# A change to a kernel

A Trainium2 kernel in raw Bass. Each change is traced through the code before it is run; then its result is given, and at the end why.

## The inputs

From the reference program:

~~~python
D_MODEL = 1024
BATCH = 1
SEQ = 512
DEPTH = 1
HG_HEADS = 8
HG_DK = 128
HG_DV = D_MODEL // HG_HEADS
HG_KWIDTH = HG_HEADS * HG_DK
HG_VWIDTH = HG_HEADS * HG_DV
HG_CHUNK = 64
AT_Q_HEADS = 16
AT_KV_HEADS = 4
AT_HEAD_DIM = D_MODEL // AT_Q_HEADS
AT_GROUP = AT_Q_HEADS // AT_KV_HEADS
WINDOW = 128
AT_BLOCK = WINDOW
AT_QWIDTH = AT_Q_HEADS * AT_HEAD_DIM
AT_KVWIDTH = AT_KV_HEADS * AT_HEAD_DIM
N_EXPERTS = 32
TOP_K = 4
D_FF_EXPERT = D_MODEL
SWIGLU_LIMIT = 7.0
SWIGLU_ALPHA = 1.702
MOE_BLOCK = 128
NORM_EPS = 1e-5
IN_SIZES = (HG_KWIDTH, HG_KWIDTH, HG_KWIDTH, HG_VWIDTH, HG_VWIDTH, AT_QWIDTH, AT_KVWIDTH, AT_KVWIDTH, D_MODEL, D_MODEL)
IN_WIDTH = sum(IN_SIZES)
IN_SPLITS = tuple(int(c) for c in np.cumsum(IN_SIZES)[:-1])
kernel_name = 'hybrid_hgrn2_swa_moe_encoder_block'
_drawn_inputs = setup_inputs
def setup_inputs(seed: int = 0) -> dict:
    key = jax.random.key(seed)
    ks = jax.random.split(key, 16)
    f32 = jnp.float32
    def nrm(k, shape, scale):
        return scale * jax.random.normal(k, shape, f32)
    x = jax.random.normal(ks[0], (BATCH, SEQ, D_MODEL), f32)
    norm_mix_gain = 1.0 + nrm(ks[1], (DEPTH, D_MODEL), 0.01)
    w_in = nrm(ks[2], (DEPTH, D_MODEL, IN_WIDTH), D_MODEL ** -0.5)
    hg_lb_fwd = nrm(ks[3], (DEPTH + 1, HG_KWIDTH), 0.1)
    hg_lb_bwd = nrm(ks[4], (DEPTH + 1, HG_KWIDTH), 0.1)
    hg_norm_gain = 1.0 + nrm(ks[5], (DEPTH, HG_DV), 0.01)
    attn_sink = nrm(ks[6], (DEPTH, AT_Q_HEADS), 0.5)
    w_out = nrm(ks[7], (DEPTH, D_MODEL, D_MODEL), D_MODEL ** -0.5)
    norm_ffn_gain = 1.0 + nrm(ks[8], (DEPTH, D_MODEL), 0.01)
    w_router = nrm(ks[9], (DEPTH, D_MODEL, N_EXPERTS), D_MODEL ** -0.5)
    b_router = nrm(ks[10], (DEPTH, N_EXPERTS), 0.01)
    w_up_gate = nrm(ks[11], (DEPTH, N_EXPERTS, D_MODEL, 2 * D_FF_EXPERT), D_MODEL ** -0.5)
    b_up_gate = nrm(ks[12], (DEPTH, N_EXPERTS, 2 * D_FF_EXPERT), 0.01)
    w_down = nrm(ks[13], (DEPTH, N_EXPERTS, D_FF_EXPERT, D_MODEL), D_FF_EXPERT ** -0.5)
    b_down = nrm(ks[14], (DEPTH, N_EXPERTS, D_MODEL), 0.01)
    final_norm_gain = 1.0 + nrm(ks[15], (D_MODEL,), 0.01)
    return {'x': x, 'norm_mix_gain': norm_mix_gain, 'w_in': w_in, 'hg_lb_fwd': hg_lb_fwd,
            'hg_lb_bwd': hg_lb_bwd, 'hg_norm_gain': hg_norm_gain, 'attn_sink': attn_sink,
            'w_out': w_out, 'norm_ffn_gain': norm_ffn_gain, 'w_router': w_router,
            'b_router': b_router, 'w_up_gate': w_up_gate, 'b_up_gate': b_up_gate,
            'w_down': w_down, 'b_down': b_down, 'final_norm_gain': final_norm_gain}
def setup_inputs(seed=0):
    import zlib
    import numpy as np
    out = dict(_drawn_inputs(seed))
    spreads = {}
    factors = {'hg_lb_fwd': 3.345,
     'hg_lb_bwd': 3.364,
     'hg_norm_gain': 2.938,
     'b_up_gate': 8.0,
     'b_down': 8.0,
     'final_norm_gain': 5.719}
    for name, (base, spread) in spreads.items():
        noise = np.random.default_rng([zlib.crc32(name.encode()), seed]).standard_normal(out[name].shape)
        drawn = base * np.exp(spread * noise) if base else spread * noise
        out[name] = __import__('jax').numpy.asarray(drawn.astype(out[name].dtype))
    for name, factor in factors.items():
        out[name] = (out[name] * factor).astype(out[name].dtype)
    return out
~~~

## The kernel

This version passes the check below. Parts that the changes do not touch are left out, as marked.

~~~python
from contextlib import ExitStack
import numpy as np
import concourse.bass as bass
from concourse import mybir
F32, F32R, BF16 = mybir.dt.float32, mybir.dt.float32r, mybir.dt.bfloat16
I32, U32 = mybir.dt.int32, mybir.dt.uint32
ALU, ACT, AX = mybir.AluOpType, mybir.ActivationFunctionType, mybir.AxisListType
P = 128
T, D = 512, 1024
NT, KD = T // P, D // P
NH = 8
CH = 64
NCH = T // CH
QH, KVH, DH = 16, 4, 64
# ... lines 15 to 43 left out
    same = (i[None] // CH) == (s // CH)
# ... lines 45 to 63 left out
def build(nc, x, norm_mix_gain, w_in, hg_lb_fwd, hg_lb_bwd, hg_norm_gain, attn_sink, w_out,
# ... lines 65 to 69 left out
    yd = nc.dram_tensor("yd", [TOPK * T, D], F32, kind="Internal").ap()
    BASE = 16512
    at = [BASE]
    def sb(name, shape, dt=F32):
        size = int(np.prod(shape[1:])) * (2 if dt == BF16 else 4)
        t = nc.alloc_sbuf_tensor_at(name, shape, dt, offset=at[0])
        at[0] += -(-size // 32) * 32
        return t
# ... lines 78 to 87 left out
    xnH = sb("xnH", [P, KD, T], F32R)
    xnL = sb("xnL", [P, KD, T], F32R)
# ... lines 90 to 97 left out
    thF = sb("thF", [P, T]); thB = sb("thB", [P, T])
    qp = sb("qp", [P, T])
    fF = sb("fF", [P, T]); fB = sb("fB", [P, T])
    kF = sb("kF", [P, T]); kB = sb("kB", [P, T])
    qdF = sb("qdF", [P, T]); qdB = sb("qdB", [P, T])
    kiF = sb("kiF", [P, T]); kiB = sb("kiB", [P, T])
# ... lines 104 to 112 stand in the diff
    kdup = sb("kdup", [P, KVH, T])
    kcur = sb("kcur", [P, T])
    av = sb("av", [P, NT, KVH * DH])
    vcur = sb("vcur", [P, NT, DH])
    sbuf_s = sb("sbuf_s", [P, 2, 3 * P])
    sbuf_p = sb("sbuf_p", [P, 2, 3 * P])
    pTs = sb("pTs", [P, 2, 3, P])
# ... lines 120 to 127 left out
    at[0] = front_work
    xt = sb("xt", [P, NT, D])
    junk = sb("junk", [P, D])
    at[0] = small_top
# ... lines 132 to 135 left out
    at[0] = max(moe_w_top, front_w_top)
    at[0] = max(at[0], front_work)
# ... lines 138 to 153 left out
    at[0] = mid_top - 3 * D * 4
    ovf = sb("ovf", [P, 4, NE * (NB - 1)])
    at[0] = moe_work
    rT = sb("rT", [P, KD, T])
    at[0] = mid_top
# ... lines 159 to 180 left out
    at[0] = moe_work + 8192
# ... lines 182 to 184 left out
    at[0] = moe_work
# ... lines 186 to 192 left out
    at[0] = small_top + 4 * 2 * FF * 4
    braw = sb("braw", [3 * NE, 3 * D])
    assert at[0] <= small_top + RAW * 2 * FF * 4
    at[0] = small_top
# ... lines 197 to 199 left out
    nc_psum = nc.alloc_psum_tensor("psum", [P, 8 * 512], F32)
    bank = [nc_psum[:, i * 512:(i + 1) * 512] for i in range(8)]
    def sem(name):
        return nc.alloc_semaphore(name)
    def sems(name, n):
        return [sem(f"{name}{i}") for i in range(n)]
    ident = cst[:, K_ID:K_TF]
    eps = cst[:, K_EPS:K_EPS + 1]
    gain_mix = [vecs[:, R_NG + k:R_NG + k + 1] for k in range(KD)]
    def mm3(ps, lh, ll, rh, rl, start, stop):
        nc.tensor.matmul(ps, lh, rh, start=start, stop=False)
        nc.tensor.matmul(ps, lh, rl, start=False, stop=False)
        return nc.tensor.matmul(ps, ll, rh, start=False, stop=stop)
    id_in, eps_in, cst_in, vec_in, bc_in = sem("id_in"), sem("eps_in"), sem("cst_in"), sem("vec_in"), sem("bc_in")
    x_in = sems("x_in", NT)
    fraw_in, wraw_in = sems("fraw_in", 4), sems("wraw_in", RAW)
    kdup_in = sem("kdup_in")
    sq0, sd0, rs0, xn0 = sem("sq0"), sem("sd0"), sem("rs0"), sem("xn0")
    xt_done, xh_done, xl_done = sem("xt_done"), sem("xh_done"), sem("xl_done")
    vecT_done, vec_ready, lb_step, lb_exp = sem("vecT_done"), sem("vec_ready"), sem("lb_step"), sem("lb_exp")
    zeroed = sem("zeroed")
    w_hi, w_lo, proj_done = sem("w_hi"), sem("w_lo"), sem("proj_done")
    kd_ready, av_ready = sem("kd_ready"), sem("av_ready")
    th_ready, f_ready, k_ready, ln_ready, cum_ready = sem("th_ready"), sem("f_ready"), sem("k_ready"), sem("ln_ready"), sem("cum_ready")
# ... lines 224 to 234 stand in the diff
    sq1, sd1, rs1, xr_ready, x2_out = sem("sq1"), sem("sd1"), sem("rs1"), sem("xr_ready"), sems("x2_out", 2)
    b_in, b_step = sem("b_in"), sem("b_step")
    mi_ready, rT_done, rT_ready, wr_in, lg_done, r_step, rexp_ready = sem("mi_ready"), sem("rT_done"), sem("rT_ready"), sem("wr_in"), sem("lg_done"), sem("r_step"), sem("rexp_ready")
    tri_ready, mask_ready, pos_done, place_ready = sem("tri_ready"), sem("mask_ready"), sem("pos_done"), sem("place_ready")
    hot_slot_ready, hot_col_ready, hot_col_p_ready, tabT_done, tab_ready = sem("hot_slot_ready"), sem("hot_col_ready"), sem("hot_col_p_ready"), sem("tabT_done"), sem("tab_ready")
    over_ready, over_out = sem("over_ready"), sem("over_out")
    p_hi, p_lo, p_used = sem("p_hi"), sem("p_lo"), sem("p_used")
    sel_ready = sems("sel_ready", 2)
    ix_ready, xg_in, xg_zero = sem("ix_ready"), sem("xg_in"), sem("xg_zero")
    xT_done, xTh_ready, xTl_ready = sem("xT_done"), sem("xTh_ready"), sem("xTl_ready")
    ucl_ready, sg_ready, act_ready = sem("ucl_ready"), sem("sg_ready"), sem("act_ready")
    aT_done, aTh_ready, aTl_ready = sem("aT_done"), sem("aTh_ready"), sem("aTl_ready")
    y_ready, y_out, experts_done = sem("y_ready"), sem("y_out"), sem("experts_done")
    yk_in, yk_edge, acc_step, sq2, sd2, rs2, fs_ready, fin_p_ready, fin_ready, out_done = sems("yk_in", NT - 2), sems("yk_edge", 2 * TOPK), sem("acc_step"), sem("sq2"), sem("sd2"), sem("rs2"), sem("fs_ready"), sem("fin_p_ready"), sem("fin_ready"), sems("out_done", 2)
    nsink_ready, ixs_ready = sem("nsink_ready"), sem("ixs_ready")
    gains_in = sem("gains_in")
    PRE_B, PRE_G = 4, 6
    UNITS = [(n, a) for n in range(NT) for a in range(2)]
    def span(n):
        tiles = [t for t in (n - 1, n, n + 1) if 0 <= t < NT]
        return tiles, (tiles[0] - (n - 1)) * P
    block_cols = [C_AQ, C_FF, C_FB, C_Q, C_V, C_G, C_GA, C_GB]
    w_in_t = w_in.rearrange("(k p) n -> p k n", p=P)
    def at_head(fn, eng):
        fn(0, True, False)
        with eng.Fori(1, NH - 1) as h:
            fn(h, False, False)
        fn(NH - 1, False, True)
    POOL_HOT = tuple(range(NT * TOPK - 3, NT * TOPK))
    def first(i):
        return isinstance(i, int) and i == 0
    def wait_split(eng, k, b):
        eng.wait_ge(p_lo, BODY * k + (b + 1))
    def high(act, k, b):
        act.wait_ge(wraw_in[b % RAW], 16 * BODY // RAW * k + 16 * (b // RAW + 1))
        if not (first(k) and b < SPLIT):
            act.wait_ge(p_used, BODY * k + (b + 1 - SPLIT))
        nc.scalar.activation(wH[:, b % SPLIT, :], wraw[:, b % RAW, :], ACT.Copy).then_inc(p_hi, 1)
    def up_at(i, over=False):
        return (i, 4) if over or first(i) else (i, 0)
# ... lines 275 to 293 left out
    with nc.Block() as block:
        @block.sync
        def _(sp):
# ... lines 297 to 304 left out
            def load_block(slot, col, free):
                src = w_in_t[:, :, bass.ds(col, P)] if not isinstance(col, int) else w_in_t[:, :, col:col + P]
# ... lines 307 to 309 left out
                sp.dma_start(fraw[:, slot, :, :], src).then_inc(fraw_in[slot], 16)
            for b, col in enumerate((C_AK, C_AK + P, C_AV, C_AV + P)):
                load_block(b, col, None)
            sp.dma_start(gainq[:, :], hg_norm_gain.to_broadcast([P, P])).then_inc(bc_in, 16)
            sp.dma_start(sinkb[:, :], attn_sink.to_broadcast([P, QH])).then_inc(bc_in, 16)
# ... lines 315 to 321 left out
            sp.wait_ge(w_lo, PRE_B + 8 * NH)
            sp.wait_ge(proj_done, PRE_G + 8 * NH)
            d_src0 = w_out.rearrange("(q k p) n -> q p k n", p=P, k=2)
            def load_piece(k, b, src):
# ... lines 326 to 329 left out
                sp.dma_start(wraw[:, b % RAW, :] if len(src.shape) == 2 else
                             wraw[:, b % RAW, :].rearrange("p (k n) -> p k n", k=2), src).then_inc(wraw_in[b % RAW], 16)
# ... lines 332 to 340 left out
            sp.wait_ge(mg_ready, NH)
            for j in range(NT):
                sp.dma_start(hres[:, j, :], x[0, j * P:(j + 1) * P, :]).then_inc(h_in, 16)
            sp.dma_start(ngain[:, :], norm_ffn_gain.to_broadcast([P, D])).then_inc(gains_in, 16)
            sp.dma_start(wr[:, :, :], w_router[0].rearrange("(k p) n -> p k n", p=P)).then_inc(wr_in, 16)
            sp.dma_start(brb[:, :], b_router.to_broadcast([P, NE])).then_inc(wr_in, 16)
            sp.dma_start(fgain[:, :], final_norm_gain.rearrange("(a n) -> a n", a=1).to_broadcast([P, D])).then_inc(gains_in, 16)
# ... lines 348 to 392 left out
        def _(pe):
# ... lines 394 to 397 left out
            for k in range(KD):
                for j in range(NT):
                    if k == 0:
                        pe.wait_ge(xn0, j + 1)
                    last = nc.tensor.transpose(bank[k][:, j * P:(j + 1) * P], xt[:, j, k * P:(k + 1) * P], ident)
# ... lines 403 to 413 left out
            def project_tokens(g, j, nblk, ready, bank_sem, bank_n):
                pe.wait_ge(w_lo, ready)
                pe.wait_ge(bank_sem, bank_n)
                ps = bank[g % 2][:, 0:nblk * P].rearrange("p (b n) -> p b n", b=nblk)
                tok = slice(j * P, (j + 1) * P)
                for k in range(KD):
                    last = mm3(ps, xnH[:, k, tok], xnL[:, k, tok], tsH[:, k, 0:nblk, :], tsL[:, k, 0:nblk, :],
                               k == 0, k == KD - 1)
                last.then_inc(proj_done, 1)
            project_cols(0, 0, True, 1, None, None)
# ... lines 424 to 452 stand in the diff
                        for qd, S, has in ((qdF, SF, n > 0), (qdB, SB, n < NCH - 1)):
                            if has:
                                last = nc.tensor.matmul(half, qd[:, tok], S[:, n, :], start=False, stop=True,
                                                        skip_group_check=True)
                last.then_inc(o_done, 1)
            def scores(h, us):
                if us[0] == 0:
                    pe.wait_ge(aq_ready, h + 1)
                    pe.wait_ge(kcur_ready, h + 1)
                for u in us:
                    n, a = UNITS[u]
# ... lines 464 to 470 stand in the diff
                                     kcur[half, tiles[0] * P:(tiles[-1] + 1) * P], start=True, stop=True).then_inc(s_done, 1)
            def turn(h, us):
                for u in us:
                    n, a = UNITS[u]
                    tiles, _ = span(n)
                    pe.wait_ge(p_ready, 8 * h + u + 1)
                    if u >= 2:
                        pe.wait_ge(pT_ready, 8 * h + (u - 1))
                    elif not first(h):
                        pe.wait_ge(kt_ready, 2 * h)
                        pe.wait_ge(sc_ready, 2 * h)
                    for i in range(len(tiles)):
# ... lines 483 to 500 stand in the diff
                if d == 0:
                    pe.wait_ge(pT_ready, 8 * h + 8)
                else:
                    pe.wait_ge(kt_ready, 2 * h + 1)
                for j in range(NT):
                    last = nc.tensor.transpose(bank[2][:, j * P:(j + 1) * P], ki[:, j * P:(j + 1) * P], ident)
# ... lines 507 to 515 stand in the diff
                if is_first:
                    project_cols(0, 0, False, pb + 1, av_ready, 3)
                else:
                    project_cols(0, 0, False, pb + 1, ts_free, 4 * h - 1)
                    updates(h - 1)
                project_cols(1, 1, False, pb + 2, av_ready if is_first else ts_free, 4 if is_first else 4 * h)
                scores(h, (0, 1))
                project_cols(2, 0, False, pb + 3, aq_ready, h + 1)
                if not is_first:
# ... lines 525 to 533 left out
                turn(h, (4, 5))
                scores(h, (6, 7))
                project_tokens(5, 1, 4, pb + 8, q_ready, h + 1)
                attend(h, (4, 5))
                turn(h, (6, 7))
                project_tokens(6, 2, 4, pb + 8, ts_free, 4 * h + 1)
# ... lines 540 to 545 stand in the diff
            output(NH - 1)
            def half_piece(kk, n):
                return slice(kk * D + n * 512, kk * D + (n + 1) * 512)
            for k in range(KD):
                b_ = 2 + k % 6
                if k >= 6:
                    pe.wait_ge(ml_done, k - 5)
                elif k == 0:
                    pe.wait_ge(mg_ready, NH)
                for j in range(NT):
                    last = nc.tensor.transpose(bank[b_][:, j * P:(j + 1) * P], merged[:, j, k * P:(k + 1) * P], ident)
# ... lines 557 to 572 left out
            def turn_rows(j):
                pe.wait_ge(xr_ready, j + 1)
                for half in range(2):
                    if j:
                        pe.wait_ge(rT_ready, 2 * (j - 1) + half + 1)
                    for k in range(4 * half, 4 * half + 4):
                        last = nc.tensor.transpose(bank[half][:, (k % 4) * P:(k % 4 + 1) * P], xr[:, j % 2, k * P:(k + 1) * P], ident)
# ... lines 580 to 604 left out
            for t in range(NT):
                nc.tensor.matmul(bank[6][:, (t + 1) * NE:(NT + 1) * NE], tri[:, 1, :],
                                 msk[:, t:t + 1, :].to_broadcast([P, NT - t, NE]), start=False, stop=False,
                                 skip_group_check=True)
# ... lines 609 to 691 left out
        def _(act):
            A = nc.scalar.activation
            act.wait_ge(lb_step, 2)
            A(lbs[:, 2:4, :], lbs[:, 0:2, :], ACT.Exp).then_inc(lb_exp, 1)
            for j in range(NT):
# ... lines 697 to 699 left out
                A(junk[:, :], xt[:, j, :], ACT.Square, accum_out=stat[:, j:j + 1]).then_inc(sq0, 1)
            for j in range(NT):
# ... lines 702 to 704 left out
                A(stat[:, 8 + j:9 + j], stat[:, j:j + 1], ACT.Sqrt, scale=1.0 / D, bias=eps).then_inc(sd0, 1)
            def split_ws(b, slot, raw_slot, raw_n, used):
# ... lines 707 to 709 left out
                A(wsH[:, slot, :, :], fraw[:, raw_slot, :, :], ACT.Copy).then_inc(w_hi, 1)
            def split_ts(b, col, raw_slot, raw_n, used):
# ... lines 712 to 714 left out
                A(tsH[:, :, col, :], fraw[:, raw_slot, :, :], ACT.Copy).then_inc(w_hi, 1)
            split_ws(0, 0, 0, 16, None)
            split_ws(1, 1, 1, 16, None)
            for k in range(KD):
                act.wait_ge(xt_done, k + 1)
                A(xnH[:, k, :], bank[k], ACT.Copy, scale=gain_mix[k]).then_inc(xh_done, 1)
# ... lines 721 to 728 left out
            def exps(h, us):
                for u in us:
                    tiles, _ = span(UNITS[u][0])
                    w = len(tiles) * P
# ... lines 733 to 735 left out
                    elif not first(h):
                        act.wait_ge(pT_done, 8 * h)
                    a = UNITS[u][1]
                    A(sbuf_p[:, a, 0:w], sbuf_s[:, a, 0:w], ACT.Exp, bias=att[:, 8 + u:9 + u], scale=SCALE,
                      accum_out=att[:, 16 + u:17 + u]).then_inc(p_ready, 1)
            def evac_pT(h, us):
                for u in us:
                    tiles, _ = span(UNITS[u][0])
# ... lines 744 to 752 stand in the diff
                act.wait_ge(proj_done, 8 * h + (PRE_G + 4 + j + 1))
                if j == 0 and not first(h):
                    act.wait_ge(att_step, 2 * h)
                A(tht[:, j, :, :], bank[j % 2][:, P:4 * P].rearrange("p (b n) -> p b n", b=3), ACT.Tanh,
                  scale=0.5).then_inc(tht_ready, 1)
            def table_ahead(func, n):
                A(stat[:, 48 + n:49 + n], eps, func)
            def norm_square(h):
                act.wait_ge(o_done, h + 1)
                A(ogt[:, :, :], bank[6].rearrange("p (j v) -> p j v", j=NT), ACT.Square).then_inc(osq_ready, 1)
            def norm_sqrt(h):
                act.wait_ge(oms_ready, h + 1)
                A(orow[:, 4:8], orow[:, 8:12], ACT.Sqrt, scale=1.0 / P, bias=eps).then_inc(osd_ready, 1)
            def exp_cum(h, d):
                cum, qd, ki = ((thF, qdF, kiF), (thB, qdB, kiB))[d]
                act.wait_ge(cum_ready, 2 * h + d + 1)
                A(qd[:, :], cum[:, :], ACT.Exp).then_inc(ec_ready, 1)
                A(ki[:, :], cum[:, :], ACT.Exp, scale=-1.0).then_inc(ec_ready, 1)
            def evac_kT(h, d):
                act.wait_ge(kT_done, 2 * h + d + 1)
# ... lines 773 to 783 stand in the diff
                    split(h, 0)
                    split(h, 1)
                act.wait_ge(proj_done, pg + 1)
                if not is_first:
                    act.wait_ge(s_done, 8 * h)
                A(aqT[:, :], bank[0], ACT.Copy).then_inc(aq_ready, 1)
                split(h, 2)
                act.wait_ge(proj_done, pg + 2)
                if not is_first:
                    act.wait_ge(ec_ready, 4 * h)
                A(thF[:, :], bank[1], ACT.Tanh, scale=0.5).then_inc(th_ready, 1)
# ... lines 795 to 799 left out
                A(thB[:, :], bank[0], ACT.Tanh, scale=0.5).then_inc(th_ready, 1)
                split(h, 6)
                split(h, 7)
                if not is_first:
# ... lines 804 to 806 left out
                if not is_first:
                    norm_sqrt(h - 1)
                act.wait_ge(proj_done, pg + 4)
                if not is_first:
                    act.wait_ge(qk_ready, 4 * h)
                A(qp[:, :], bank[1], ACT.Tanh, scale=0.5).then_inc(th_ready, 1)
# ... lines 813 to 816 left out
                A(fF[:, :], fF[:, :], ACT.Ln).then_inc(ln_ready, 1)
                A(fB[:, :], fB[:, :], ACT.Ln).then_inc(ln_ready, 1)
                token_gates(h, 0)
                if not is_last:
# ... lines 821 to 823 left out
                if not is_first:
                    act.wait_ge(o_done, h)
# ... lines 826 to 828 left out
                if not is_last:
                    split(h + 1, 1)
                evac_pT(h, (6, 7))
                exp_cum(h, 1)
                act.wait_ge(nm_ready, 8 * h + 8)
# ... lines 834 to 844 stand in the diff
            norm_square(NH - 1)
            norm_sqrt(NH - 1)
            for k in range(KD):
                act.wait_ge(mT_done, k + 1)
                A(mTH[:, k, :], bank[2 + k % 6], ACT.Copy).then_inc(mh_done, 1)
            high(act, 0, 3)
            def second_norm(j):
# ... lines 852 to 855 left out
                A(xr[:, j % 2, :], hres[:, j, :], ACT.Square, accum_out=stat[:, 16 + j:17 + j]).then_inc(sq1, 1)
                act.wait_ge(sq1, j + 1)
                A(stat[:, 24 + j:25 + j], stat[:, 16 + j:17 + j], ACT.Sqrt, scale=1.0 / D, bias=eps).then_inc(sd1, 1)
            def rows_turned(j):
                for half in range(2):
                    act.wait_ge(rT_done, 2 * j + half + 1)
                    A(rT[:, 4 * half:4 * half + 4, j * P:(j + 1) * P],
                      bank[half].rearrange("p (k t) -> p k t", k=4), ACT.Copy).then_inc(rT_ready, 1)
# ... lines 864 to 874 left out
            for j in range(NT):
                A(gst[:, j, 0:4], v8[:, j, 0:4], ACT.Exp, bias=gst[:, j, 4:5], accum_out=gst[:, j, 5:6]).then_inc(rexp_ready, 1)
            def x_high(i, last_up):
                for b_ in range(2):
# ... lines 879 to 881 left out
                    A(xTH[:, 4 * b_:4 * b_ + 4, :], bank[6 + b_][:, 0:4 * BLK].rearrange("p (k s) -> p k s", k=4), ACT.Copy).then_inc(xTh_ready, 1)
# ... lines 883 to 889 left out
            def silu(i, over=False):
# ... lines 891 to 893 left out
                A(sg[0:BLK, :], hu[0:BLK, 0:FF], ACT.Silu, scale=ALPHA).then_inc(sg_ready, 1)
            def y_evac(i, over=False):
# ... lines 896 to 898 left out
                A(ysb[0:BLK, :], ybank[0:BLK, :], ACT.Copy).then_inc(y_ready, 1)
# ... lines 900 to 946 left out
            for j in range(NT):
# ... lines 948 to 950 left out
                A(fin[:, j % 2, :], acc[:, j % 2, :], ACT.Square, accum_out=stat[:, 32 + j:33 + j]).then_inc(sq2, 1)
                act.wait_ge(sq2, j + 1)
                A(stat[:, 40 + j:41 + j], stat[:, 32 + j:33 + j], ACT.Sqrt, scale=1.0 / D, bias=eps).then_inc(sd2, 1)
                if j < NT - 1:
                    act.wait_ge(rs2, j + 1)
                    A(fin[:, j % 2, :], acc[:, j % 2, :], ACT.Copy, scale=stat[:, 44 + j:45 + j]).then_inc(fs_ready, 1)
        @block.vector
        def _(dve):
# ... lines 959 to 974 left out
            V.tensor_tensor(lbs[:, 5, :], lbs[:, 2, :], lbs[:, 3, :], ALU.add).then_inc(lb_step, 1)
# ... lines 976 to 980 left out
            for t, (m, a) in ((fa, (-0.5, 0.5)), (fb_, (0.5, 0.5)), (fn, (0.25, -0.25)), (fk, (-0.25, 0.25))):
                V.tensor_scalar(t[:, :], lbs[:, 7, :], m, a, ALU.mult, ALU.add).then_inc(lb_step, 1)
# ... lines 983 to 1002 left out
            for kt_ in range(2):
                dve.wait_ge(proj_done, kt_ + 1)
                V.tensor_copy(kdup[0:DH, 2 * kt_, :], bank[kt_][0:DH, :]).then_inc(kd_ready, 1)
                V.tensor_copy(kdup[DH:P, 2 * kt_ + 1, :], bank[kt_][DH:P, :]).then_inc(kd_ready, 1)
            split(0, 1)
            for j in range(NT):
# ... lines 1009 to 1026 stand in the diff
                for u in us:
                    n, a = UNITS[u]
                    tiles, c0 = span(n)
                    w = len(tiles) * P
                    dve.wait_ge(s_done, 8 * h + u + 1)
                    if u >= 2:
                        dve.wait_ge(p_ready, 8 * h + (u - 1))
                    elif not first(h):
                        dve.wait_ge(p_ready, 8 * h)
                    V.scalar_tensor_tensor(out=sbuf_s[:, a, 0:w], in0=cst[:, K_REL + c0:K_REL + c0 + w],
                                           scalar=cst[:, bass.ds(2 * h + (K_SL + a), 1)], in1=bank[4 + a][:, 0:w],
                                           op0=ALU.mult, op1=ALU.add).then_inc(s_ready, 1)
                for u in us:
                    n, a = UNITS[u]
                    w = len(span(n)[0]) * P
                    dve.wait_ge(s_ready, 8 * h + u + 1)
                    V.tensor_reduce(att[:, u:u + 1], sbuf_s[:, a, 0:w], AX.X, ALU.max).then_inc(mx_ready, 1)
                for u in us:
                    a = UNITS[u][1]
                    dve.wait_ge(mx_ready, 8 * h + u + 1)
                    if u == 0 and not first(h):
# ... lines 1048 to 1050 left out
            def gate(h, d):
                th, f, k = ((thF, fF, kF), (thB, fB, kB))[d]
                dve.wait_ge(th_ready, 3 * h + d + 1)
                if d == 0 and not first(h):
                    dve.wait_ge(qk_ready, 4 * h)
                col = bass.ds(h + 8 * d, 1)
                V.tensor_scalar(f[:, :], th[:, :], fa[:, col], fb_[:, col], ALU.mult, ALU.add).then_inc(f_ready, 1)
                V.tensor_scalar(k[:, :], th[:, :], fn[:, col], fk[:, col], ALU.mult, ALU.add).then_inc(k_ready, 1)
            def cumulate(h, d):
# ... lines 1060 to 1064 left out
                V.tensor_tensor_scan(th[:, ::step], cst[:, K_KF:K_KB] if d == 0 else cst[:, K_KB:K_REL][:, ::-1],
                                     f[:, ::step], 0.0, ALU.mult, ALU.add).then_inc(cum_ready, 1)
            def chunk_decay(h, d):
                qd, dc, c = ((qdF, dcF, CH - 1), (qdB, dcB, 0))[d]
                dve.wait_ge(ec_ready, 4 * h + 2 * d + 2)
                V.tensor_copy(dc[:, :], qd[:, :].rearrange("p (n c) -> p n c", c=CH)[:, :, c]).then_inc(dc_ready, 1)
            def token_tile(h, j):
                dve.wait_ge(tht_ready, 4 * h + j + 1)
                if j == 0 and not first(h):
                    dve.wait_ge(mg_ready, h)
                    dve.wait_ge(U_done, 2 * h)
                V.tensor_copy(vv[:, j, :], bank[j % 2][:, 0:P]).then_inc(v_ready, 1)
                V.scalar_tensor_tensor(out=G1[:, j, :], in0=tht[:, j, 0, :], scalar=1.0, in1=bank[j % 2][:, P:2 * P],
                                       op0=ALU.add, op1=ALU.mult).then_inc(ts_free, 1)
                dve.wait_ge(ts_free, 4 * h + j + 1)
                V.scalar_tensor_tensor(out=G1[:, j, :], in0=tht[:, j, 1, :], scalar=1.0, in1=G1[:, j, :],
# ... lines 1081 to 1087 stand in the diff
            def norm_stats(h):
                dve.wait_ge(osq_ready, h + 1)
                V.tensor_reduce(orow[:, 8:12], ogt[:, :, :], AX.X, ALU.add).then_inc(oms_ready, 1)
            def gated_output(h):
                dve.wait_ge(osd_ready, h + 1)
                V.reciprocal(orow[:, 12:16], orow[:, 4:8]).then_inc(ors_ready, 1)
                dve.wait_ge(ors_ready, h + 1)
                dve.wait_ge(G1_ready, 4 * h + 4)
                for j in range(NT):
                    V.scalar_tensor_tensor(out=ogt[:, j, :], in0=bank[6][:, j * P:(j + 1) * P], scalar=orow[:, 12 + j:13 + j],
                                           in1=G1[:, j, :], op0=ALU.mult, op1=ALU.mult).then_inc(og_ready, 1)
                dve.wait_ge(og_ready, 4 * h + 4)
                dve.wait_ge(ma_ready, h + 1)
                m = merged[:, :, bass.ds(h * P, P)]
                V.tensor_tensor(m, m, ogt[:, :, :], ALU.add).then_inc(mg_ready, 1)
            def sink_sum(h, part):
                if part == 0:
                    dve.wait_ge(nm_ready, 8 * h + 8)
                    V.tensor_tensor(att[:, 24:32].rearrange("p (n a) -> p n a", a=2),
                                    att[:, 8:16].rearrange("p (n a) -> p n a", a=2),
                                    sinkb[:, bass.ds(2 * h, 2)].unsqueeze(1).to_broadcast([P, NT, 2]), ALU.add).then_inc(l_step, 1)
                else:
                    dve.wait_ge(se_ready, h + 1)
                    dve.wait_ge(p_ready, 8 * h + 8)
                    V.tensor_tensor(att[:, 40:48], att[:, 32:40], att[:, 16:24], ALU.add).then_inc(l_step, 1)
                    dve.wait_ge(l_step, 3 * h + 2)
# ... lines 1114 to 1122 stand in the diff
                V.scalar_tensor_tensor(out=attn1[:, :, :], in0=tht[:, :, 2, :], scalar=1.0, in1=attn1[:, :, :],
                                       op0=ALU.add, op1=ALU.mult).then_inc(att_step, 1)
                dve.wait_ge(att_step, 2 * h + 2)
                V.tensor_copy(merged[:, :, bass.ds(h * P, P)], attn1[:, :, :]).then_inc(ma_ready, 1)
            def head(h, is_first, is_last):
                split(h, 2)
                if not is_first:
# ... lines 1130 to 1136 left out
                if not is_first:
# ... lines 1138 to 1142 left out
                if not is_first:
                    gated_output(h - 1)
                dve.wait_ge(th_ready, 3 * h + 3)
                V.scalar_tensor_tensor(out=qp[:, :], in0=qp[:, :], scalar=1.0, in1=bank[1], op0=ALU.add,
# ... lines 1147 to 1151 left out
                if not is_last:
# ... lines 1153 to 1189 left out
            def second_norm(j):
# ... lines 1191 to 1194 left out
                for n in range(2):
                    hs = hres[:, j, n * 512:(n + 1) * 512]
                    V.tensor_tensor(hs, hs, bank[2 * j + n], ALU.add).then_inc(h_ready, 1)
# ... lines 1198 to 1223 left out
            with nc.allow_low_precision(reason="a sum of zeros and at most one one"):
                V.tensor_reduce(msk[:, 0:NT, :], oh[:, :, :, :].rearrange("p j k e -> p j e k"), AX.X, ALU.add).then_inc(mask_ready, 1)
# ... lines 1226 to 1233 left out
            V.scalar_tensor_tensor(out=colf[:, :].rearrange("p (j k) -> p j k", j=NT), in0=idf[:, :, 0:TOPK], scalar=float(NBC),
                                   in1=blk_[:, :].rearrange("p (j k) -> p j k", j=NT), op0=ALU.mult,
                                   op1=ALU.add).then_inc(place_ready, 1)
# ... lines 1237 to 1252 left out
            V.tensor_scalar(tab[:, :, 0], tab[:, :, 1], NONE | (T - 1), None, ALU.bitwise_and).then_inc(tab_ready, 1)
# ... lines 1254 to 1353 left out
            def gather_sum(j):
# ... lines 1355 to 1358 left out
                for k in range(TOPK):
# ... lines 1360 to 1363 left out
                    V.scalar_tensor_tensor(out=acc[:, j % 2, :], in0=yk[:, j, k, :], scalar=gates[:, j, k:k + 1],
                                           in1=acc[:, j % 2, :] if k else hres[:, j, :], op0=ALU.mult, op1=ALU.add).then_inc(acc_step, 1)
# ... lines 1366 to 1376 left out
                if j:
                    final_norm(j - 1)
            final_norm(NT - 1)
        @block.gpsimd
        def _(gp):
# ... lines 1382 to 1388 stand in the diff
                src, dst = (slice(0, DH), slice(DH, P)) if kv % 2 == 0 else (slice(DH, P), slice(0, DH))
                gp.wait_ge(kd_ready, 2 * (kv // 2) + 2)
                gp.dma_start(kdup[dst, kv, :], kdup[src, kv, :]).then_inc(kdup_in, 16)
            gp.wait_ge(kdup_in, 16 * KVH)
            gp.wait_ge(av_ready, NT)
            def decayed(h, d):
                qd, ki, k = ((qdF, kiF, kF), (qdB, kiB, kB))[d]
# ... lines 1396 to 1399 left out
                G.tensor_tensor(qd[:, :], qp[:, :], qd[:, :], ALU.mult).then_inc(qk_ready, 1)
                G.tensor_tensor(ki[:, :], k[:, :], ki[:, :], ALU.mult).then_inc(qk_ready, 1)
            def kv_of(h):
                kv = h // 2
                if not first(h):
                    gp.wait_ge(s_done, 8 * h)
# ... lines 1406 to 1412 stand in the diff
                decayed(h, 1)
# ... lines 1414 to 1433 stand in the diff
            gp.wait_ge(mg_ready, NH)
            G.memset(msk[:, NT, :], 0.0).then_inc(tri_ready, 1)
            G.tensor_copy(tri[:, :, :], cst[:, K_LT:K_CD].rearrange("p (a s) -> p a s", a=2)).then_inc(tri_ready, 1)
            gp.wait_ge(b_in, 16 * 6)
            step = [0]
# ... lines 1439 to 1442 left out
            chain(G.tensor_scalar(braw[:, FF:2 * FF], braw[:, FF:2 * FF], 1.0, None, ALU.add))
            chain(G.tensor_copy(bias[:, :], braw[:, :]))
            for left in (2 * NE, NE):
                chain(G.tensor_tensor(braw[0:left, :], braw[0:left, :], bias[0:left, :], ALU.subtract))
                chain(G.tensor_copy(bias[0:left, :], braw[0:left, :]))
            assert step[0] == BIAS_STEPS
            gp.wait_ge(lg_done, NT)
            G.memset(xg[:, :], 0.0).then_inc(xg_zero, 1)
            gp.wait_ge(p_used, 4)
            gp.wait_ge(place_ready, 1)
            for n in POOL_HOT:
                G.tensor_scalar(hot_col[:, n, :], cst[:, K_IO:K_LT], colf[:, n:n + 1], cst[:, K_AS + n:K_AS + n + 1],
# ... lines 1455 to 1459 left out
            last_token, last_assignment = gp.to_reg(T - 1), gp.to_reg(TOPK * T - 1)
            def gather(i, code):
                if not first(i):
                    gp.wait_ge(xT_done, 2 * i)
                src = tab[:, code, :] if isinstance(code, int) else tab[:, bass.ds(code, 1), :].rearrange("p o c -> p (o c)")
                G.tensor_copy(ixg[:, :], src).then_inc(ix_ready, 1)
# ... lines 1466 to 1470 left out
            def scatter(i, code):
                src = tab[:, code, :] if isinstance(code, int) else tab[:, bass.ds(code, 1), :].rearrange("p o c -> p (o c)")
# ... lines 1473 to 1477 left out
                G.tensor_copy(ixs[:, :], src).then_inc(ixs_ready, 1)
# ... lines 1479 to 1497 left out
            G.memset(done[:, :], 0.0).then_inc(experts_done, 1)
            gp.wait_ge(gains_in, 32)
            for j in range(NT - 1):
                gp.wait_ge(fs_ready, j + 1)
                G.tensor_tensor(fin[:, j % 2, :], fin[:, j % 2, :], fgain[:, :], ALU.mult).then_inc(fin_p_ready, 1)
# ... lines 1503 to 1516 left out
~~~

## The check

Each version is built for the chip and then run in the instruction-level simulator with its race detector on. The run must end, and the outputs must be finite and agree with the reference within bounds. A version can fail by a data race, a semaphore race, a deadlock, NaN or inf, wrong values, a read of memory that it has not written, or a refusal by the build. The simulator fills memory that was never written with NaN and refuses most reads of bytes that still belong to an earlier tile.

## Change 1, to the kernel above

~~~diff
--- before.py
+++ after.py
@@ -104,9 +104,10 @@
     dcF = sb("dcF", [P, NCH]); dcB = sb("dcB", [P, NCH])
     ktF = sb("ktF", [P, NT, P]); ktB = sb("ktB", [P, NT, P])
     scF = sb("scF", [P, NT, P]); scB = sb("scB", [P, NT, P])
+    ss = sb("ss", [P, NT, P])
     SF = sb("SF", [P, NCH, P]); SB = sb("SB", [P, NCH, P])
     vv = sb("vv", [P, NT, P])
-    vab = sb("vab", [P, NT, 2, P])
+    oT = sb("oT", [P, T])
     tht = sb("tht", [P, NT, 3, P])
     G1 = sb("G1", [P, NT, P])
     aqT = sb("aqT", [P, T])
@@ -224,11 +225,12 @@
     q_ready, ec_ready, dc_ready, qk_ready = sem("q_ready"), sem("ec_ready"), sem("dc_ready"), sem("qk_ready")
     kT_done, kt_ready, sc_done, sc_ready = sem("kT_done"), sem("kt_ready"), sem("sc_done"), sem("sc_ready")
     U_done, st_ready, o_done = sem("U_done"), sem("st_ready"), sem("o_done")
-    tht_ready, v_ready, ts_free, G1_step, G1_ready, vab_ready = sem("tht_ready"), sem("v_ready"), sem("ts_free"), sem("G1_step"), sem("G1_ready"), sem("vab_ready")
+    tht_ready, v_ready, ts_free, G1_step, G1_ready, ss_ready = sem("tht_ready"), sem("v_ready"), sem("ts_free"), sem("G1_step"), sem("G1_ready"), sem("ss_ready")
     osq_ready, oms_ready, osd_ready, ors_ready, og_ready, mg_ready = sem("osq_ready"), sem("oms_ready"), sem("osd_ready"), sem("ors_ready"), sem("og_ready"), sem("mg_ready")
     aq_ready, kcur_ready, vcur_ready = sem("aq_ready"), sem("kcur_ready"), sem("vcur_ready")
     s_done, s_ready, mx_ready, nm_ready, p_ready = sem("s_done"), sem("s_ready"), sem("mx_ready"), sem("nm_ready"), sem("p_ready")
     pT_done, pT_ready, att_done = sem("pT_done"), sem("pT_ready"), sem("att_done")
+    oT_ready, oT_done = sem("oT_ready"), sem("oT_done")
     se_ready, l_step, att_step, ma_ready = sem("se_ready"), sem("l_step"), sem("att_step"), sem("ma_ready")
     mT_done, mh_done, ml_done = sem("mT_done"), sem("mh_done"), sem("ml_done")
     wo_done, h_in, h_ready = sem("wo_done"), sem("h_in"), sem("h_ready")
@@ -424,29 +426,26 @@
             project_cols(1, 1, False, 2, None, None)
             for j, (s_, n_) in enumerate(((kd_ready, 2), (kd_ready, 4), (av_ready, 1), (av_ready, 2))):
                 project_tokens(2 + j, j, 2, 4, s_, n_)
-            U4 = nc_psum[:, 4 * 512:6 * 512].rearrange("p (n v) -> p n v", n=NCH)
-            U6 = nc_psum[:, 6 * 512:8 * 512].rearrange("p (n v) -> p n v", n=NCH)
             def updates(h):
-                pe.wait_ge(vab_ready, 2 * h + 2)
-                for d, (kt, U) in enumerate(((ktF, U4), (ktB, U6))):
+                pe.wait_ge(v_ready, 4 * h + 4)
+                for d, kt in enumerate((ktF, ktB)):
                     pe.wait_ge(kt_ready, 2 * h + d + 1)
                     if d == 0:
-                        pe.wait_ge(s_ready, 8 * h + 8)
-                    else:
                         pe.wait_ge(att_step, 2 * h + 1)
-                        if not first(h):
-                            pe.wait_ge(og_ready, 4 * h)
+                    elif not first(h):
+                        pe.wait_ge(og_ready, 4 * h)
                     for j in range(NT):
-                        last = nc.tensor.matmul(U[:, 2 * j:2 * j + 2, :], kt[:, j, :], vab[:, j, :, :],
-                                                start=True, stop=True)
+                        for c in range(2):
+                            rows_of = slice(c * CH, (c + 1) * CH)
+                            last = nc.tensor.matmul(bank[4 + 2 * d + c][:, j * P:(j + 1) * P], kt[rows_of, j, :],
+                                                    vv[rows_of, j, :], start=True, stop=True)
                     last.then_inc(U_done, 1)
             def output(h):
-                pe.wait_ge(st_ready, 14 * h + 14)
-                pe.wait_ge(sc_ready, 2 * h + 2)
+                pe.wait_ge(st_ready, 16 * h + 16)
+                pe.wait_ge(ss_ready, h + 1)
                 for j in range(NT):
                     ps = bank[6][:, j * P:(j + 1) * P]
-                    nc.tensor.matmul(ps, scF[:, j, :], vv[:, j, :], start=True, stop=False, skip_group_check=True)
-                    nc.tensor.matmul(ps, scB[:, j, :], vv[:, j, :], start=False, stop=False, skip_group_check=True)
+                    nc.tensor.matmul(ps, ss[:, j, :], vv[:, j, :], start=True, stop=False, skip_group_check=True)
                     for c in range(2):
                         n = 2 * j + c
                         tok, half = slice(n * CH, (n + 1) * CH), bank[6][c * CH:(c + 1) * CH, j * P:(j + 1) * P]
@@ -464,7 +463,7 @@
                     if u >= 2:
                         pe.wait_ge(s_ready, 8 * h + (u - 1))
                     elif not first(h):
-                        pe.wait_ge(st_ready, 14 * (h - 1) + 1)
+                        pe.wait_ge(st_ready, 16 * (h - 1) + 2)
                     tiles, c0 = span(n)
                     half = slice(a * DH, (a + 1) * DH)
                     nc.tensor.matmul(bank[4 + a][:, 0:len(tiles) * P], aqT[half, n * P:(n + 1) * P],
@@ -483,18 +482,24 @@
                         last = nc.tensor.transpose(bank[2 + a][:, i * P:(i + 1) * P], sbuf_p[:, a, i * P:(i + 1) * P], ident)
                     last.then_inc(pT_done, 1)
             def attend(h, us):
-                for u in us:
-                    n, a = UNITS[u]
-                    tiles, _ = span(n)
-                    pe.wait_ge(pT_ready, 8 * h + u + 1)
-                    if u == 0:
-                        pe.wait_ge(vcur_ready, h + 1)
-                        if not first(h):
-                            pe.wait_ge(st_ready, 14 * h)
-                    for i, t in enumerate(tiles):
-                        last = nc.tensor.matmul(bank[7][:, n * P + a * DH:n * P + (a + 1) * DH], pTs[:, a, i, :],
-                                                vcur[:, t, :], start=i == 0, stop=i == len(tiles) - 1)
-                    last.then_inc(att_done, 1)
+                n = UNITS[us[0]][0]
+                tiles, _ = span(n)
+                pe.wait_ge(pT_ready, 8 * h + us[1] + 1)
+                if us[0] == 0:
+                    pe.wait_ge(vcur_ready, h + 1)
+                    if not first(h):
+                        pe.wait_ge(st_ready, 16 * h)
+                for i, t in enumerate(tiles):
+                    for a in range(2):
+                        last = nc.tensor.matmul(bank[7][a * DH:(a + 1) * DH, n * P:(n + 1) * P], vcur[:, t, :],
+                                                pTs[:, a, i, :], start=i == 0, stop=i == len(tiles) - 1)
+                last.then_inc(att_done, 1)
+            def turn_attention(h):
+                pe.wait_ge(oT_ready, h + 1)
+                pe.wait_ge(s_ready, 8 * h + 8)
+                for j in range(NT):
+                    last = nc.tensor.transpose(bank[4][:, j * P:(j + 1) * P], oT[:, j * P:(j + 1) * P], ident)
+                last.then_inc(oT_done, 1)
             def keys_and_chunk_scores(h, d):
                 ki, qd = ((kiF, qdF), (kiB, qdB))[d]
                 pe.wait_ge(qk_ready, 4 * h + 2 * d + 2)
@@ -507,9 +512,10 @@
                 last.then_inc(kT_done, 1)
                 if d == 1:
                     pe.wait_ge(sc_ready, 2 * h + 1)
-                for j in range(NT):
-                    tok = slice(j * P, (j + 1) * P)
-                    last = nc.tensor.matmul(bank[3][:, tok], ki[:, tok], qd[:, tok], start=True, stop=True)
+                for n in range(NCH):
+                    tok = slice(n * CH, (n + 1) * CH)
+                    last = nc.tensor.matmul(bank[3][n % 2 * CH:(n % 2 + 1) * CH, tok], ki[:, tok], qd[:, tok],
+                                            start=True, stop=True, skip_group_check=True)
                 last.then_inc(sc_done, 1)
             def head(h, is_first, is_last):
                 pg, pb = 8 * h + PRE_G, 8 * h + PRE_B
@@ -540,6 +546,7 @@
                 attend(h, (6, 7))
                 keys_and_chunk_scores(h, 0)
                 project_tokens(7, 3, 4, pb + 8, ts_free, 4 * h + 2)
+                turn_attention(h)
                 keys_and_chunk_scores(h, 1)
             at_head(head, pe)
             updates(NH - 1)
@@ -744,9 +751,9 @@
                     a = UNITS[u][1]
                     act.wait_ge(pT_done, 8 * h + u + 1)
                     if u >= 2:
-                        act.wait_ge(att_done, 8 * h + (u - 1))
+                        act.wait_ge(att_done, 4 * h + u // 2)
                     elif not first(h):
-                        act.wait_ge(att_done, 8 * h)
+                        act.wait_ge(att_done, 4 * h)
                     A(pTs[:, a, 0:len(tiles), :], bank[2 + a][:, 0:len(tiles) * P].rearrange("p (i s) -> p i s", s=P),
                       ACT.Copy).then_inc(pT_ready, 1)
             def token_gates(h, j):
@@ -773,11 +780,11 @@
                 if d == 0 and not first(h):
                     act.wait_ge(U_done, 2 * h)
                 A((ktF, ktB)[d][:, :, :], bank[2].rearrange("p (j s) -> p j s", j=NT), ACT.Copy).then_inc(kt_ready, 1)
-            def values_by_chunk(h):
-                act.wait_ge(v_ready, 4 * h + 4)
-                act.wait_ge(U_done, 2 * h)
-                A(vab[0:CH, :, 0, :], vv[0:CH, :, :], ACT.Copy).then_inc(vab_ready, 1)
-                A(vab[CH:P, :, 1, :], vv[CH:P, :, :], ACT.Copy).then_inc(vab_ready, 1)
+            def evac_oT(h):
+                act.wait_ge(att_done, 4 * h + 4)
+                if not first(h):
+                    act.wait_ge(oT_done, h)
+                A(oT[:, :], bank[7], ACT.Copy).then_inc(oT_ready, 1)
             def head(h, is_first, is_last):
                 pg = 8 * h + PRE_G
                 if is_first:
@@ -834,11 +841,11 @@
                 act.wait_ge(l_step, 3 * h + 1)
                 A(att[:, 32:40], att[:, 24:32], ACT.Exp).then_inc(se_ready, 1)
                 token_gates(h, 2)
+                evac_oT(h)
                 evac_kT(h, 0)
                 token_gates(h, 3)
                 evac_kT(h, 1)
             at_head(head, act)
-            values_by_chunk(NH - 1)
             for q in range(3):
                 high(act, 0, q)
             table_ahead(ACT.Sqrt, 0)
@@ -1009,18 +1016,22 @@
                 dve.wait_ge(proj_done, 2 + j + 1)
                 V.tensor_scalar(av[:, j, :], bank[j % 2][:, 0:KVH * DH], 0.5, None, ALU.mult).then_inc(av_ready, 1)
             def states(h, d):
-                U, S, dc = ((nc_psum[:, 4 * 512:6 * 512], SF, dcF), (nc_psum[:, 6 * 512:8 * 512], SB, dcB))[d]
-                U = U.rearrange("p (n v) -> p n v", n=NCH)
-                n0 = 14 * h + 7 * d
+                S, dc = ((SF, dcF), (SB, dcB))[d]
+                U = [bank[4 + 2 * d + c].rearrange("p (j v) -> p j v", j=NT) for c in range(2)]
+                n0 = 16 * h + 8 * d
                 dve.wait_ge(U_done, 2 * h + d + 1)
                 if not first(h):
                     dve.wait_ge(o_done, h)
-                src, dst = ((0, 7), (1, 8)) if d == 0 else ((1, 8), (0, 7))
-                V.tensor_tensor(S[:, dst[0]:dst[1], :], U[:, src[0]:src[1], :],
-                                dc[:, src[0]:src[1]].unsqueeze(2).to_broadcast([P, 7, P]), ALU.mult).then_inc(st_ready, 1)
+                move = 1 if d == 0 else -1
+                for c in range(2):
+                    js = [j for j in range(NT) if 0 <= 2 * j + c + move < NCH]
+                    src = slice(2 * js[0] + c, 2 * js[-1] + c + 1, 2)
+                    dst = slice(2 * js[0] + c + move, 2 * js[-1] + c + move + 1, 2)
+                    V.tensor_tensor(S[:, dst, :], U[c][:, js[0]:js[-1] + 1, :],
+                                    dc[:, src].unsqueeze(2).to_broadcast([P, len(js), P]), ALU.mult).then_inc(st_ready, 1)
                 for s in range(6):
                     n, b = (2 + s, 1 + s) if d == 0 else (5 - s, 6 - s)
-                    dve.wait_ge(st_ready, n0 + (s + 1))
+                    dve.wait_ge(st_ready, n0 + (s + 2))
                     V.scalar_tensor_tensor(out=S[:, n, :], in0=S[:, b, :], scalar=dc[:, b:b + 1], in1=S[:, n, :],
                                            op0=ALU.mult, op1=ALU.add).then_inc(st_ready, 1)
             def softmax_front(h, us):
@@ -1081,7 +1092,7 @@
                                        op0=ALU.add, op1=ALU.mult).then_inc(G1_step, 1)
             def mask_scores(h, d):
                 sc, m = ((scF, K_TF), (scB, K_TB))[d]
-                dve.wait_ge(zeroed, 3)
+                dve.wait_ge(zeroed, 2)
                 dve.wait_ge(sc_done, 2 * h + d + 1)
                 V.copy_predicated(sc[:, :, :], cst[:, m:m + P].bitcast(I32).unsqueeze(1).to_broadcast([P, NT, P]),
                                   bank[3].rearrange("p (j c) -> p j c", j=NT)).then_inc(sc_ready, 1)
@@ -1114,9 +1125,9 @@
                     V.reciprocal(att[:, 48:56], att[:, 40:48]).then_inc(l_step, 1)
             def gated_attention(h):
                 dve.wait_ge(l_step, 3 * h + 3)
-                dve.wait_ge(att_done, 8 * h + 8)
+                dve.wait_ge(oT_done, h + 1)
                 V.tensor_tensor(attn1[:, :, :].rearrange("p j (a d) -> p (j a) d", a=2),
-                                bank[7].rearrange("p (g d) -> p g d", d=DH),
+                                bank[4].rearrange("p (g d) -> p g d", d=DH),
                                 att[:, 48:56].unsqueeze(2).to_broadcast([P, 8, DH]), ALU.mult).then_inc(att_step, 1)
                 dve.wait_ge(att_step, 2 * h + 1)
                 dve.wait_ge(tht_ready, 4 * h + 4)
@@ -1382,7 +1393,6 @@
             G = nc.gpsimd
             G.memset(scF[:, :, :], 0.0).then_inc(zeroed, 1)
             G.memset(scB[:, :, :], 0.0).then_inc(zeroed, 1)
-            G.memset(vab[:, :, :, :], 0.0).then_inc(zeroed, 1)
             gp.wait_ge(bc_in, 32)
             G.tensor_scalar(nsink[:, :], sinkb[:, :], -1.0, None, ALU.mult).then_inc(nsink_ready, 1)
             for kv in range(KVH):
@@ -1406,7 +1416,7 @@
                 src = kdup[:, kv, :] if isinstance(h, int) else kdup[:, bass.ds(kv, 1), :].rearrange("p o t -> p (o t)")
                 G.tensor_copy(kcur[:, :], src).then_inc(kcur_ready, 1)
                 if not first(h):
-                    gp.wait_ge(att_done, 8 * h)
+                    gp.wait_ge(att_done, 4 * h)
                 G.tensor_copy(vcur[:, :, :], av[:, :, bass.ds(kv * DH, DH)]).then_inc(vcur_ready, 1)
             def head(h, is_first, is_last):
                 decayed(h, 0)
@@ -1414,20 +1424,13 @@
                 for j in range(NT):
                     gp.wait_ge(G1_step, 4 * h + j + 1)
                     G.tensor_tensor(G1[:, j, :], G1[:, j, :], gainq[:, :], ALU.mult).then_inc(G1_ready, 1)
-                if is_last:
-                    return
-                gp.wait_ge(zeroed, 3)
-                gp.wait_ge(v_ready, 4 * h + 4)
+                if not is_last:
+                    kv_of(h + 1)
+                gp.wait_ge(sc_ready, 2 * h + 2)
                 if not is_first:
-                    gp.wait_ge(U_done, 2 * h)
-                gp.wait_ge(G1_ready, 4 * h + 4)
-                G.tensor_copy(vab[0:CH, :, 0, :], vv[0:CH, :, :]).then_inc(vab_ready, 1)
-                gp.wait_ge(zeroed, 3)
-                gp.wait_ge(vab_ready, 2 * h + 1)
-                G.tensor_copy(vab[CH:P, :, 1, :], vv[CH:P, :, :]).then_inc(vab_ready, 1)
-                gp.wait_ge(vab_ready, 2 * h + 2)
-                kv_of(h + 1)
-            gp.wait_ge(zeroed, 3)
+                    gp.wait_ge(o_done, h)
+                G.tensor_tensor(ss[:, :, :], scF[:, :, :], scB[:, :, :], ALU.add).then_inc(ss_ready, 1)
+            gp.wait_ge(zeroed, 2)
             gp.wait_ge(lb_step, 10)
             kv_of(0)
             at_head(head, gp)
~~~

### Trace

1. Hunks in order.
- SBUF: `ss` [P,4,128] and `oT` [P,512] added, `vab` [P,4,2,128] removed: 2048+2048−4096 = 0 bytes.
- Semaphores: `vab_ready` becomes `ss_ready`; `oT_ready`, `oT_done` added.
- PE `updates`: K=64 matmuls into `bank[4 + 2*d + c]`; waits on `v_ready`; the `s_ready` wait goes.
- PE `output`: `st_ready` 16h+16, `ss_ready`, one matmul on `ss`.
- `scores`: `st_ready` 16(h−1)+2.
- `attend`: transposed result in bank 7, one `att_done` per pair; new `turn_attention` into bank 4.
- `keys_and_chunk_scores`: eight 64×64 matmuls into bank 3.
- PE `head`: calls `turn_attention(h)`.
- ACT: `att_done` counts rescaled; `evac_oT` replaces `values_by_chunk`.
- DVE: `states` makes 8 increments per direction; `zeroed` 2; `gated_attention` reads bank 4 after `oT_done`.
- GpSimd: `vab` work removed; `ss = scF + scB`.

2. `st_ready` counts. Each direction gives 2+6 = 8, so 16 per head. For d=0, c=0: js=0..3, src 0,2,4,6, dst 1,3,5,7. For c=1: js=0..2, src 1,3,5, dst 2,4,6. For d=1, c=0: js=1..3, src 2,4,6, dst 1,3,5. For c=1: js=0..3, src 1,3,5,7, dst 0,2,4,6. Coverage matches the old 1..7 and 0..6. At s=0 the chain waits n0+2, both multiplies. For h=1 `scores` waits for 2, both reads of banks 4 and 5. `attend` waits for 16h, past the bank 7 read. The counts agree.

3. `updates`. `kt[rows_of, j, :]` and `vv[rows_of, j, :]` both start at partition 0 or 64; the output is 128 partitions by 128 columns. Do two row tiles share a bank? c=0 goes to bank 4 or 6 and c=1 to bank 5 or 7, so no. Readers of the banks:
- Bank 4: `gated_attention`, covered by `att_step` ≥ 2h+1.
- Bank 5: `softmax_front`, covered because `att_step` follows `oT_done`, which follows `pe.wait_ge(s_ready, 8 * h + 8)`.
- Bank 7: `evac_oT`, covered by `oT_ready` in the same chain.
- Bank 6: `og_ready` 4h.

The removed `s_ready` wait is thus replaced.

4. `attend` and `att_done`. There are four increments per head, if `attend` is called on pairs as `(4, 5)` and `(6, 7)` are; the calls for the first two pairs are left out. `evac_pT` for u=2,3 waits 4h+1, for u=4,5 4h+2, for u=6,7 4h+3: each time the previous pair, which read both halves of `pTs`. `kv_of(h+1)` waits 4(h+1). `pT_ready` ≥ 8h+us[1]+1 covers both units. The two groups, a=0 on partitions 0–63 and a=1 on 64–127, both use `start=i == 0` and interleave. The Trainium skill, page "PSUM — Partial Sum Buffer", states that a first matmul clears written-bits only on the quadrants it writes, and that groups in different quadrants of one bank are independent. a=0 holds quadrants 0–1 and a=1 quadrants 2–3, so the sums survive on the chip. These matmuls carry no `skip_group_check`; the Trainium skill does not say what that check accepts, so this stays open.

5. `oT` path. Bank 7 holds [(a,d), token], all 128×512 written after four pairs. `evac_oT` waits `att_done` 4h+4, and `oT_done` h for the previous transposes' reads of `oT`. The transposes give bank 4 [token, j·128 + a·64 + d], the layout `p (g d)` that bank 7 had before. Is there a cycle? PE reaches `turn_attention` after `attend(6,7)`, `keys_and_chunk_scores(h,0)` and `project_tokens(7, ...)`. ACT reaches `evac_oT` after `token_gates(h, 2)`, whose projection precedes `attend(6,7)`. PE does not need `evac_kT(h,0)` until afterwards. The position of `gated_attention` in the DVE `head` is left out.

6. `ss`. GpSimd waits `sc_ready` 2h+2 and `o_done` h, the previous read of `ss`; `output` waits `ss_ready` h+1. Can `mask_scores(h+1)` overwrite `scF` during the add? ACT has `act.wait_ge(o_done, h)` ahead of `exp_cum(h, 1)`, and `o_done` follows `ss_ready`; the place of `exp_cum(h, 0)` is left out. GpSimd's own `decayed(h+1, 0)` also comes after the add. `output(h-1)` is issued inside PE `head(h)`, so the GpSimd wait on `o_done` forms no cycle.

7. Bank 3 writes. The old loop wrote `bank[3][:, tok]` over 128 partitions for four 128-column tiles: the whole bank. The new loop by hand:
- n=0: partitions 0–63, columns 0–63.
- n=1: partitions 64–127, columns 64–127.
- n=2: partitions 0–63, columns 128–191.
- n=7: partitions 64–127, columns 448–511.

The off-diagonal blocks, such as partitions 64–127 × columns 0–63, are no longer written here. The diagonal values match the old ones.

8. Bank 3 read. `copy_predicated` takes `bank[3].rearrange("p (j c) -> p j c", j=NT)`, the whole bank. Were the off-diagonal bytes ever written? The prologue transposes `bank[k][:, j*P:(j+1)*P]` for k in 0..7, so bank 3 is fully written, in the one tensor `nc_psum`. `turn` later puts finite probabilities into columns 0–383. The stale bytes are initialised and finite. Do they reach `sc`? The old matmul put nonzero cross-chunk products there, and `same = (i[None] // CH) == (s // CH)` enters the constants; the mask lines are left out, but the chunked result needed those blocks deselected. `scF` and `scB` keep their memset zeros there. Ordering: the last `turn` writes precede the score matmuls on PE, and `sc_done` is attached to the last matmul. The Trainium skill, page "TensorE: Matmul & The Clock Gate", states that matmuls finish in program order, which makes one increment sound. ACT's `evac_pT` read of bank 3 is covered by `pT_ready` 8h+8.

9. Removed waits. `values_by_chunk` and the GpSimd block guarded `vab`, which is gone. `vv` is rewritten after `mg_ready` h and `U_done` 2h, covering `output` and `updates`. The GpSimd wait on `G1_ready` guarded no remaining access. `zeroed` reaches 2 from two memsets, matching both printed waits. A call of `values_by_chunk` inside ACT `head` would break the build; the printed `head` lines show none, and the last-head call is removed. `updates(h)` overwrites nothing in banks 0/1.

10. Remaining bank hazards. `turn_attention(h)` writes bank 4 after all eight score reads of head h. `scores(h+1)` writes bank 4 after `updates(h)` and the bank reads of `states(h,0)`, which follow `att_step` 2h+1. The later `bank[2 + k % 6]` transposes wait `mg_ready` 8, after `ma_ready` 8 and hence after the bank 4 read. Summing `scF + scB` in fp32 before the matmul alters only rounding.

11. Weighing. No printed line gives a certain fault. The riskiest new access is the transpose into bank 4 and its reuse by `updates`, closed by `pe.wait_ge(s_ready, 8 * h + 8)` and `pe.wait_ge(att_step, 2 * h + 1)`. Possible but unshown: a refusal of the interleaved groups in `attend`, or a cycle through the unprinted DVE order. The forecast is a pass.

Verdict before the run: it passes the check (chance of passing: 62 in 100).

### Result

The version passed the check. It also gave the right result on a Trainium2 chip.

## Why change 1 passed

A near version failed with a data race:

~~~text
PsumBankConflict: PSUM bank conflict (core 0): PE WRITE(psum) and the earlier PE WRITE(psum) both use PSUM bank 5, partitions 0-31, and nothing orders them: the earlier instruction is PE instruction #473 and engine PE is only synchronized with PE instructions through #433. PSUM collision: two Tensor Engine matmuls from different row tiles (stationary operands at SBUF partitions 64 and 0, tiling mode 64x128) write the same PSUM bank quadrant (partitions 0-127 and 0-127) without ordering. The PE array runs different row tiles of one tiling mode concurrently; on trn2 this is NRT error 1004 (PSUM_COLLISION) at 4 or more fp32 columns per matmul and silently wrong sums at 1-2 columns.
[cut]
~~~

From that version to this one (the hunks that bear on the fault; 4 others are left out):

~~~diff
--- before.py
+++ after.py
@@ -252,5 +253,4 @@
     PRE_B, PRE_G = 4, 6
     UNITS = [(n, a) for n in range(NT) for a in range(2)]
-    CHUNK_PAIRS = (0, 5, 2, 7, 4, 1, 6, 3)
     def span(n):
         tiles = [t for t in (n - 1, n, n + 1) if 0 <= t < NT]
@@ -427,9 +427,7 @@
             for j, (s_, n_) in enumerate(((kd_ready, 2), (kd_ready, 4), (av_ready, 1), (av_ready, 2))):
                 project_tokens(2 + j, j, 2, 4, s_, n_)
-            U4 = nc_psum[:, 4 * 512:6 * 512].rearrange("p (n v) -> p n v", n=NCH)
-            U6 = nc_psum[:, 6 * 512:8 * 512].rearrange("p (n v) -> p n v", n=NCH)
             def updates(h):
                 pe.wait_ge(v_ready, 4 * h + 4)
-                for d, (kt, U) in enumerate(((ktF, U4), (ktB, U6))):
+                for d, kt in enumerate((ktF, ktB)):
                     pe.wait_ge(kt_ready, 2 * h + d + 1)
                     if d == 0:
@@ -437,15 +435,16 @@
                     elif not first(h):
                         pe.wait_ge(og_ready, 4 * h)
-                    for n in CHUNK_PAIRS:
-                        rows_of = slice(n % 2 * CH, (n % 2 + 1) * CH)
-                        last = nc.tensor.matmul(U[:, n, :], kt[rows_of, n // 2, :], vv[rows_of, n // 2, :],
-                                                start=True, stop=True)
+                    for j in range(NT):
+                        for c in range(2):
+                            rows_of = slice(c * CH, (c + 1) * CH)
+                            last = nc.tensor.matmul(bank[4 + 2 * d + c][:, j * P:(j + 1) * P], kt[rows_of, j, :],
+                                                    vv[rows_of, j, :], start=True, stop=True)
                     last.then_inc(U_done, 1)
             def output(h):
-                pe.wait_ge(st_ready, 14 * h + 14)
+                pe.wait_ge(st_ready, 16 * h + 16)
                 pe.wait_ge(ss_ready, h + 1)
                 for j in range(NT):
                     ps = bank[6][:, j * P:(j + 1) * P]
-                    nc.tensor.matmul(ps, scF[:, j, :], vv[:, j, :], start=True, stop=False, skip_group_check=True)
+                    nc.tensor.matmul(ps, ss[:, j, :], vv[:, j, :], start=True, stop=False, skip_group_check=True)
                     for c in range(2):
                         n = 2 * j + c
@@ -1018,16 +1017,20 @@
                 V.tensor_scalar(av[:, j, :], bank[j % 2][:, 0:KVH * DH], 0.5, None, ALU.mult).then_inc(av_ready, 1)
             def states(h, d):
-                U, S, dc = ((nc_psum[:, 4 * 512:6 * 512], SF, dcF), (nc_psum[:, 6 * 512:8 * 512], SB, dcB))[d]
-                U = U.rearrange("p (n v) -> p n v", n=NCH)
-                n0 = 14 * h + 7 * d
+                S, dc = ((SF, dcF), (SB, dcB))[d]
+                U = [bank[4 + 2 * d + c].rearrange("p (j v) -> p j v", j=NT) for c in range(2)]
+                n0 = 16 * h + 8 * d
                 dve.wait_ge(U_done, 2 * h + d + 1)
                 if not first(h):
                     dve.wait_ge(o_done, h)
-                src, dst = ((0, 7), (1, 8)) if d == 0 else ((1, 8), (0, 7))
-                V.tensor_tensor(S[:, dst[0]:dst[1], :], U[:, src[0]:src[1], :],
-                                dc[:, src[0]:src[1]].unsqueeze(2).to_broadcast([P, 7, P]), ALU.mult).then_inc(st_ready, 1)
+                move = 1 if d == 0 else -1
+                for c in range(2):
+                    js = [j for j in range(NT) if 0 <= 2 * j + c + move < NCH]
+                    src = slice(2 * js[0] + c, 2 * js[-1] + c + 1, 2)
+                    dst = slice(2 * js[0] + c + move, 2 * js[-1] + c + move + 1, 2)
+                    V.tensor_tensor(S[:, dst, :], U[c][:, js[0]:js[-1] + 1, :],
+                                    dc[:, src].unsqueeze(2).to_broadcast([P, len(js), P]), ALU.mult).then_inc(st_ready, 1)
                 for s in range(6):
                     n, b = (2 + s, 1 + s) if d == 0 else (5 - s, 6 - s)
-                    dve.wait_ge(st_ready, n0 + (s + 1))
+                    dve.wait_ge(st_ready, n0 + (s + 2))
                     V.scalar_tensor_tensor(out=S[:, n, :], in0=S[:, b, :], scalar=dc[:, b:b + 1], in1=S[:, n, :],
                                            op0=ALU.mult, op1=ALU.add).then_inc(st_ready, 1)
~~~

The weakest place was `updates`. Its new K=64 matmuls take `kt[rows_of, j, :]` from SBUF partition 0 or 64, so they run on two row tiles, and each writes all 128 output partitions. The deciding rule comes from the Trainium skill, page "PSUM — Partial Sum Buffer": matmuls from different row tiles must not write one bank and quadrant at the same time, and software has to order them. The message states the same rule.

The near version wrote `U[:, n, :]` with `U4` over banks 4 and 5, four chunks per bank. `CHUNK_PAIRS = (0, 5, 2, 7, 4, 1, 6, 3)` sends 5 and 7 (row 64) to bank 5, then 4 (row 0) to bank 5, with no wait between. The message names bank 5 and stationary partitions 64 and 0; #473 is likely chunk 5 or 7, the later write likely chunk 4.

This version writes `bank[4 + 2 * d + c]`: c=0 reaches banks 4 and 6, c=1 banks 5 and 7, one row tile per bank. `states` reads `U[c]` with two multiplies, hence 8 `st_ready` increments per direction and 16 per head. The kernel before the change used K=128 matmuls on the zero-padded `vab`, a single row tile. The chip run also gave the right result.

The trace in hindsight. Step 3 decided it: "c=0 goes to bank 4 or 6 and c=1 to bank 5 or 7", the line that the near version lacked. The result settles these doubts: the check accepts the interleaved groups of `attend` (step 4), the unprinted DVE order forms no cycle (step 5), the stale off-diagonal bytes of bank 3 do not spoil the output (step 8), and no call of `values_by_chunk` remains (step 9). Steps 4, 5, 6, 8 and 9 rested on left-out lines: the first two `attend` calls, the place of `gated_attention`, the place of `exp_cum(h, 0)`, the mask constants and parts of ACT `head`.

To carry over. When a matmul is split along K so that its operands start at different SBUF partitions (0 and 64), list the bank and output quadrants of every piece over the whole loop. Pieces from different row tiles of one tiling mode that share a bank and quadrant need separate banks or quadrants, or a wait or an explicit drain between them; a reordered issue sequence does not order them.
